# A change to a kernel

A Trainium2 kernel in raw Bass. Each change is traced through the code before it is run; then its result is given, and at the end why.

## The inputs

From the reference program:

~~~python
D_MODEL = 1024
BATCH = 1
SEQ = 256
DEPTH = 1
MEM_LEN = 256
EPS = 1e-6
LRU_WIDTH = 512
LRU_BLOCKS = 8
LRU_BLOCK = LRU_WIDTH // LRU_BLOCKS
CONV_WIDTH = 4
LRU_C = 8.0
MLA_HEADS = 8
QK_NOPE = 64
QK_ROPE = 32
QK_HEAD = QK_NOPE + QK_ROPE
V_DIM = 64
Q_LORA = 256
KV_LORA = 128
MLA_WIDTH = MLA_HEADS * V_DIM
ROPE_THETA = 10000.0
Q_BLOCK = 128
MIX_WIDTH = LRU_WIDTH + MLA_WIDTH
OFF_Y = LRU_WIDTH
OFF_CQ = 2 * LRU_WIDTH
OFF_CKV = OFF_CQ + Q_LORA
OFF_KR = OFF_CKV + KV_LORA
IN_COLS = OFF_KR + QK_ROPE
MEM_HEADS = 4
MEM_HEAD_DIM = 128
MEM_WIDTH = MEM_HEADS * MEM_HEAD_DIM
D_FF = 2816
FFN_CONV = 3
DEPTH_2 = 2
HEAD_DIM = 64
N_ATTN_HEADS = D_MODEL // HEAD_DIM
N_DIFF_HEADS = N_ATTN_HEADS // 4
DIL_GROUPS = ((128, 1), (512, 4), (2048, 16))
HEADS_PER_DIL = (N_ATTN_HEADS - N_DIFF_HEADS) // len(DIL_GROUPS)
N_DIL_HEADS = HEADS_PER_DIL * len(DIL_GROUPS)
DIL_WIDTH = N_DIL_HEADS * HEAD_DIM
DIFF_QK_DIM = HEAD_DIM // 2
DIFF_V_WIDTH = N_DIFF_HEADS * HEAD_DIM
def setup_inputs(seed=0):
    out = dict(first_inputs(seed))
    for name, value in second_inputs(seed + 1).items():
        if name != "x":
            out[name + "_2"] = value
    return out
def setup_inputs(seed=0):
    import zlib
    import numpy as np
    out = dict(_drawn_inputs(seed))
    spreads = {}
    factors = {'lru_b_a': 8.0,
     'lru_b_i': 8.0,
     'mem_attn_norm': 6.776,
     'mem_norm': 3.802,
     'mem_q_norm': 3.429,
     'mem_k_norm': 3.421,
     'ffn_conv_b': 3.707,
     'attn_norm_2': 2.848,
     'dil_q_gain_2': 8.0,
     'dil_k_gain_2': 8.0,
     'diff_q_gain_2': 8.0,
     'diff_k_gain_2': 5.434,
     'diff_lambda_q2_2': 6.539,
     'diff_lambda_k2_2': 2.824,
     'diff_out_gain_2': 24.886,
     'hgrn_norm_2': 33.785,
     'hgrn_out_gain_2': 109.476,
     'ffn_norm_2': 8.0,
     'moe_norm_2': 7.232}
    for name, (base, spread) in spreads.items():
        noise = np.random.default_rng([zlib.crc32(name.encode()), seed]).standard_normal(out[name].shape)
        drawn = base * np.exp(spread * noise) if base else spread * noise
        out[name] = __import__('jax').numpy.asarray(drawn.astype(out[name].dtype))
    for name, factor in factors.items():
        out[name] = (out[name] * factor).astype(out[name].dtype)
    return out
~~~

## The kernel

This version passes the check below. Parts that the changes do not touch are left out, as marked.

~~~python
import math
import numpy as np
import concourse.bass as bass
from concourse import mybir
F32 = mybir.dt.float32
I32 = mybir.dt.int32
U32 = mybir.dt.uint32
ALU = mybir.AluOpType
ACT = mybir.ActivationFunctionType
AX = mybir.AxisListType.X
P = 128
S = 256
WORK = 13312
TT = S // P
D = 1024
KD = D // P
EPS = 1e-6
HALF = 512
UNIT = 2048
RAW = 7
SPLIT = 3
LRU_W = 512
LC = LRU_W // P
Q_LORA, KV_LORA, ROPE = 256, 128, 32
HEADS, NOPE, QK, VD = 8, 64, 96, 64
TAIL = Q_LORA + KV_LORA + ROPE
D_FF = 2816
FT = D_FF // P
# ... lines 29 to 32 left out
NE, FE = 8, 3584
ECH = FE // HALF
E_UNITS = 6 * ECH
# ... lines 36 to 43 left out
CONST, N_CONST = offsets([("ident", P), ("ones", P), ("inv_freq", ROPE // 2), ("reset", S),
                          ("chunk_causal", P), ("tie", NE * NE), ("slot", P), ("before", P), ("dist", 4 * (P + S))])
COLS, N_COLS = offsets([("attn_norm", KD), ("mem_attn_norm", KD), ("mem_norm", KD), ("ffn_norm", KD),
                        ("attn_norm_2", KD), ("ffn_norm_2", KD), ("hgrn_norm_2", KD), ("moe_norm_2", KD),
                        ("q_a_norm", 2), ("kv_a_norm", 1), ("lru_out_norm", LC), ("mla_out_norm", LC),
                        ("mem_q_norm", 1), ("mem_k_norm", 1), ("lru_conv_w", 8 * LC), ("lru_conv_b", 2 * LC),
# ... lines 50 to 56 stand in the diff
F32R = mybir.dt.float32r
UNITS_AT, N_FIXED = offsets([("w_in", 4), ("w_in_tail", 2), ("w_uq", 1), ("w_ukv", 1), ("w_out", 4), ("w_mem_kv", 4),
                             ("w_mem_q", 2), ("w_mem_o", 2), ("w_up", FT), ("w_down", FT // 2), ("attn_w_in", 12),
                             ("attn_w_out", 4), ("ffn_gate_up", FT), ("ffn_w_down", FT // 2), ("hgrn_w_in", 16),
                             ("hgrn_w_out", 4)])
N_UNITS = N_FIXED + NE * E_UNITS
FIRST_RAW = N_FIXED % RAW
assert E_UNITS % RAW == 0 and E_UNITS % SPLIT == 0
EXPERT_ORDER = []
for _c in range(ECH + 1):
    if _c < ECH:
        EXPERT_ORDER += [("gate", _c, 0), ("gate", _c, 1), ("up", _c, 0), ("up", _c, 1)]
    if _c > 0:
        EXPERT_ORDER += [("down", _c - 1, 0), ("down", _c - 1, 1)]
UNIT_OF = {u: j for j, u in enumerate(EXPERT_ORDER)}
DIL_SLOPES = [2.0 ** (-8.0 * (h + 1) / 16) for h in range(16)]
NORMS = ["attn_norm", "mem_attn_norm", "mem_norm", "ffn_norm", "attn_norm_2", "ffn_norm_2", "hgrn_norm_2", "moe_norm_2"]
def build(nc, units_d, consts_d, cols_d, rows_d, moe_gain_d, lru_w_d, x_d, mem_d, pos_d, out_d):
# ... lines 75 to 77 left out
    wh = sb("wh", [SPLIT, UNIT], F32R)
    wl = sb("wl", [SPLIT, UNIT], F32R)
# ... lines 80 to 85 left out
    junk = sb("junk", [HALF])
# ... lines 87 to 90 left out
    small = sb("small", [416])
# ... lines 92 to 95 left out
    ps = nc.alloc_psum_tensor("ps", [P, 8, HALF], F32)
# ... lines 97 to 101 left out
    def area(at, *shape, of=None):
        n = int(np.prod(shape))
        assert at + n <= WORK
        v = (work if of is None else of)[:, at:at + n]
        if len(shape) == 2:
            v = v.rearrange("p (a b) -> p a b", a=shape[0])
        if len(shape) == 3:
            v = v.rearrange("p (a b c) -> p a b c", a=shape[0], b=shape[1])
        return v
    def const(name, n, at=0):
        return consts[:, CONST[name] + at:CONST[name] + at + n]
    def col(name, c, n=1):
        return cols[:, COLS[name] + c:COLS[name] + c + n]
    def row(name, n):
        return rows[:, ROWS[name]:ROWS[name] + n]
# ... lines 117 to 136 left out
    def sem(name):
        shared = place.get(name, (name, 0))[0]
        if shared not in sems:
            sems[shared] = nc.alloc_semaphore(shared)
        return sems[shared]
    def reached(name, value):
        return sem(name), value + place.get(name, (name, 0))[1]
# ... lines 144 to 147 left out
    tail = area(0, TT, TAIL)
# ... lines 149 to 154 left out
    z = xrp.rearrange("p a b -> p (a b)")[:, 0:1024].rearrange("p (a b) -> p a b", a=4)
    root = [hP[:, 4 * d:4 * d + 4, :] for d in range(2)]
    mq = area(832, 2 * HEADS, QK)
    mk = area(2368, 2 * HEADS, QK)
# ... lines 159 to 165 stand in the diff
    lru_w = area(11264, 16, P)
    mem = area(0, TT, D)
    memTh, memTl = area(2048, KD, S, of=work_r), area(10240, KD, S, of=work_r)
    eq, ek, ev = area(4096, TT, HALF), area(5120, TT, HALF), area(6144, TT, HALF)
# ... lines 170 to 184 left out
    state = junk[:, 0:512].rearrange("p (h v) -> p h v", h=4)
# ... lines 186 to 195 left out
    Gw = junk[:, 0:256].rearrange("p (t s) -> p t s", t=TT)
# ... lines 197 to 250 left out
    warm = tiny(1)
    mla_gain = tiny(2)
    sp = {k: tiny(8) for k in ("a", "b", "c", "s", "s2", "p", "out")}
# ... lines 254 to 259 stand in the diff
    attn_ms, attn_std = junk[:, 128:208], junk[:, 208:288]
    rh, rl = sb("rh", [KD * NE], F32R), sb("rl", [KD * NE], F32R)
    alpha = sb("alpha", [2, 24])
    rt = junk[:, 324:404].rearrange("p (i t e) -> p i t e", i=5, t=TT)
    rcmp = [area(12288 + 128 * i, TT * NE * NE) for i in range(2)]
    gates = junk[:, 256:290].rearrange("p (e t) -> p e t", t=TT)
    slots = junk[:, 290:324].rearrange("p (e t) -> p e t", t=TT)
# ... lines 267 to 272 left out
    def counted(ins, name, by=1):
# ... lines 274 to 276 left out
    def _(pe):
        def unit(n):
            pe.wait_ge(sem("lo_made"), n + 1)
            return wh[:, n % SPLIT, :], wl[:, n % SPLIT, :]
        def release(n, name):
            released[n] = reached(name, counts[name])
        def split_product(out, terms, first=True, last=True, ready=None):
            for j, (sh, sl, mh, ml) in enumerate(terms):
# ... lines 285 to 375 left out
        def transposes(stage, blocks, banks, evacuated):
            for g in range(0, len(blocks), 4):
                b = banks[(g // 4) % len(banks)]
                if g // 4 >= len(banks):
                    pe.wait_ge(*reached(evacuated, g // 4 - len(banks) + 1))
                for j, src in enumerate(blocks[g:g + 4]):
                    w = src.shape[-1]
                    ins = nc.tensor.transpose(ps[0:w, b, j * P:(j + 1) * P], src, ident)
                counted(ins, stage)
# ... lines 385 to 420 left out
        w = unit(UNITS_AT["w_ukv"])
        pe.wait_ge(*reached("lru_done", 1))
        for t in range(TT):
            for h in range(2):
                ts, hs = slice(t * P, (t + 1) * P), slice(h * HALF, (h + 1) * HALF)
# ... lines 426 to 434 stand in the diff
        transposes("mla_oT_ps", [xn[:, t, c * P:(c + 1) * P] for c in range(LC) for t in range(TT)], [0, 1], "")
        pe.wait_ge(*reached("mla_oT", LC))
        pe.wait_ge(*reached("lru_outT", 1))
# ... lines 438 to 499 left out
        for half in range(2):
# ... lines 501 to 556 left out
        before = const("before", P)
# ... lines 558 to 562 left out
        pe.sem_inc(sem("unit_used"), 3)
# ... lines 564 to 574 left out
        def experts(first, last):
            with nc.tensor.Fori(first, last) as e:
                def unit_of(what):
                    j = UNIT_OF[what]
                    pe.wait_ge(sem("lo_made"), e * E_UNITS + (N_FIXED + j + 1))
# ... lines 580 to 582 left out
                for c in range(ECH + 1):
                    b = 2 * (c % 2)
                    if c < ECH:
                        if c == 0:
                            pe.wait_ge(sem("bank7_free"), e * 3 + 2)
                        pe.wait_ge(sem("hidden"), e * ECH + (c + 1))
# ... lines 589 to 605 left out
                    if c > 0:
# ... lines 607 to 613 left out
                        pe.wait_ge(sem("expert_hid"), e * ECH + d + 1)
# ... lines 615 to 633 left out
        def transposed(e, c):
            pe.wait_ge(sem("hidden"), e * ECH + (c + 3))
            if c == 0:
                pe.wait_ge(sem("out_added"), (e + 1) * 4)
            else:
                pe.wait_ge(sem("expert_hid"), e * ECH + c)
# ... lines 640 to 664 left out
                sp_.dma_start(rows[:], rows_d.partition_broadcast(P)).then_inc(sem("late_params"), 16)
                sp_.dma_start(consts[:, small_consts:], consts_d[:, small_consts:]).then_inc(sem("late_params"), 16)
# ... lines 667 to 691 left out
    def _(act):
        A = nc.scalar.activation
        made = [0]
        def hi_to(m):
            for n in range(made[0], m):
                act.wait_ge(raw_loaded[n % RAW], 16 * (n // RAW + 1))
                if n >= SPLIT:
                    act.wait_ge(*released[n - SPLIT])
                A(wh[:, n % SPLIT, :], raw[:, n % RAW, :], ACT.Copy).then_inc(sem("hi_made"), 1)
            made[0] = max(made[0], m)
        def norm(name, ahead):
# ... lines 703 to 710 left out
            for t in range(TT):
                if name in NORM_NEEDS:
                    act.wait_ge(*reached("x_ready", NORM_NEEDS[name] - (2 if t == 0 else 0)))
                A(xn[:, t, :], src[:, t, :], ACT.Square, accum_out=ssq[:, 2 * i + t:2 * i + t + 1]).then_inc(sem("norm_ssq"), 1)
# ... lines 715 to 719 left out
            dst = memTh if name == "mem_norm" else hTh
            for c in range(KD):
                act.wait_ge(*reached("norm_transposed", 4 * i + c // 2 + 1))
                A(dst[:, c, :], ps[:, c // 2, (c % 2) * S:(c % 2 + 1) * S], ACT.Identity,
                  scale=col(name, c)).then_inc(sem("norm_hi"), 1)
            hi_to(ahead)
        def sqrt_of(dst, src, ready, done):
            act.wait_ge(*reached(ready, 1))
            A(dst, src, ACT.Sqrt).then_inc(sem(done), 1)
        def attention(stage):
# ... lines 730 to 732 left out
            for i in range(n + 1):
# ... lines 734 to 743 left out
                if j >= 0:
# ... lines 745 to 748 left out
                    A(a["pT"][j % 2][:, 0:u["nk"]], ps[:, 2 + j % 2, 0:u["nk"]], ACT.Copy).then_inc(sem(stage + "_att_probsT"), 1)
        def oT_high(stage, groups):
            for g in range(groups):
                act.wait_ge(*reached(stage + "_oT_ps", g + 1))
                A(hTh[:, 2 * g:2 * g + 2, :], ps[:, g, :].rearrange("p (a b) -> p a b", a=2),
                  ACT.Copy).then_inc(sem(stage + "_oT_hi"), 1)
        norm("attn_norm", 3)
        act.wait_ge(*reached("lam_abs", 1))
        A(sp["b"], sp["a"], ACT.Exp, scale=-1.0).then_inc(sem("lam_exp"), 1)
        for j in range(2 * LC):
            act.wait_ge(*reached("lru_in", j + 1))
            c = j % LC
            dst = xrp[:, c, 3:3 + S] if j < LC else yg[:, c, :]
            A(dst, ps[:, (4 + j) % 8, 0:S], ACT.Copy).then_inc(sem("lru_in_copied"), 1)
            if j % 2 == 1:
                hi_to(j // 2 + 4)
        for t in range(TT):
            act.wait_ge(*tile_of("tail", t))
            A(tail[:, t, :], ps[:, 4 + t, 0:TAIL], ACT.Copy).then_inc(sem("tail_copied"), 1)
        hi_to(UNITS_AT["w_ukv"] + 2)
        for d in range(2):
            for c in range(LC):
                act.wait_ge(*reached("lru_gates", d * LC + c + 1))
                A(ra[d][:, c, :], ps[:, d * 4 + c, 0:S], ACT.Sigmoid, bias=col("lru_b_a", d * LC + c))
                A(ri[d][:, c, :], ps[:, d * 4 + c, S:2 * S], ACT.Sigmoid,
                  bias=col("lru_b_i", d * LC + c)).then_inc(sem("lru_sigmoid"), 1)
        act.wait_ge(*reached("gelu_z", 1))
        A(z, z, ACT.Sigmoid, scale=2.0 * math.sqrt(2.0 / math.pi)).then_inc(sem("gelu_sig"), 1)
        act.wait_ge(*reached("softplus", 1))
        act.wait_ge(*reached("lru_sigmoid", 8))
        for d in range(2):
            for c in range(LC):
                s = sp["out"][:, d * LC + c:d * LC + c + 1]
                A(th[d][:, c, :], ra[d][:, c, :], ACT.Tanh, scale=s).then_inc(sem("lru_tanh"), 1)
        act.wait_ge(*reached("lru_tanh", 8))
        for d in range(2):
            A(root[d], th[d][:], ACT.Ln, scale=-1.0, bias=ones[:, 0:1]).then_inc(sem("lru_ln"), 1)
        for d in range(2):
            act.wait_ge(*reached("lru_ln", d + 1))
            A(root[d], root[d], ACT.Exp, scale=-0.5).then_inc(sem("lru_root"), 1)
        for d in range(2):
            for c in range(LC):
                s = sp["out"][:, d * LC + c:d * LC + c + 1]
                A(ra[d][:, c, :], ra[d][:, c, :], ACT.Exp, scale=s).then_inc(sem("lru_a"), 1)
        for d in range(2):
            act.wait_ge(*reached("lru_ln", 2))
            A(th[d][:], th[d][:], ACT.Sqrt, scale=-2.0).then_inc(sem("lru_mult"), 1)
        act.wait_ge(*reached("lru_gated", 1))
        A(th[0][:], ri[0][:], ACT.Square).then_inc(sem("lru_sq"), 1)
        sqrt_of(ri[1][:, 0, :], ri[1][:, 1, :], "lru_ms", "lru_std")
        for j, (t, a, b) in enumerate(((0, 0, 256), (1, 0, 256), (0, 256, 384), (1, 256, 384))):
# ... lines 800 to 804 left out
            A(junk[:, 0:b - a], tail[:, t, a:b], ACT.Square, accum_out=lat["ssq"][:, j:j + 1]).then_inc(sem("latent_ssq"), 1)
        sqrt_of(lat["std"], lat["ms"], "latent_ms", "latent_std")
        act.wait_ge(*reached("lru_scaled", LC))
        A(hTh[:, 0:LC, :], th[0][:], ACT.Copy).then_inc(sem("lru_hi"), 1)
        act.wait_ge(*reached("latent_transposed", 1))
        for c in range(3):
            g = col("q_a_norm", c) if c < 2 else col("kv_a_norm", 0)
# ... lines 812 to 817 stand in the diff
                  ps[:, 4 + 2 * t + h, 0:384].rearrange("p (a b) -> p a b", a=4), ACT.Copy).then_inc(sem("mla_q_copied"), 1)
        for t in range(TT):
            for h in range(2):
                act.wait_ge(*reached("mla_kv", 2 * t + h + 1))
                kv = ps[:, 2 * t + h, :].rearrange("p (a b) -> p a b", a=4)
# ... lines 823 to 839 stand in the diff
            if t == 0:
                act.wait_ge(*reached("latent_ssq", 4))
            else:
                act.wait_ge(*reached("mla_ssq", 1))
            A(junk[:, 0:HALF], mo[:, t, :], ACT.Square, accum_out=osq["ssq"][:, t:t + 1]).then_inc(sem("mla_ssq"), 1)
        sqrt_of(osq["std"], osq["ms"], "mla_ms", "mla_std")
        for c in range(LC):
            act.wait_ge(*reached("mla_oT_ps", c // 2 + 1))
            A(hTh[:, LC + c, :], ps[:, c // 2, (c % 2) * S:(c % 2) * S + S], ACT.Identity,
              scale=col("mla_out_norm", c)).then_inc(sem("mla_oT_hi"), 1)
        hi_to(UNITS_AT["w_mem_kv"] + 2)
# ... lines 851 to 854 left out
        for j in range(6):
            if j % 2 == 0:
                hi_to(UNITS_AT["w_mem_kv"] + j + 4)
            act.wait_ge(*tile_of("mem_in", j))
            dst = (ek, ev, eq)[j // 2]
            A(dst[:, j % 2, :], ps[:, j, :], ACT.Copy).then_inc(sem("mem_in_copied"), 1)
            if j % 2 == 1:
                hi_to(UNITS_AT["w_mem_kv"] + j + 4)
        for i in range(2):
            act.wait_ge(*reached("mem_head_ms", i + 1))
            A(heads_st[1][:, 32 + 8 * i:40 + 8 * i], heads_st[0][:, 32 + 8 * i:40 + 8 * i],
              ACT.Sqrt).then_inc(sem("mem_head_std"), 1)
        for j in range(8):
            act.wait_ge(*reached("mem_qkT_ps", j // 2 + 1))
            h = j % 4
            A((eqT if j < 4 else ekT)[:, h, :], ps[:, j // 2, (j % 2) * S:(j % 2) * S + S], ACT.Identity,
              scale=col("mem_q_norm" if j < 4 else "mem_k_norm", 0)).then_inc(sem("mem_qkT"), 1)
# ... lines 872 to 875 left out
        for f in range(FT + 2):
            if f < FT:
# ... lines 878 to 880 left out
                for i in range(2):
                    c = f + i * FT
                    ins = A(cv[f % 4][i], ps[:, f % 4, i * S:(i + 1) * S], ACT.Identity,
                            scale=col("ffn_conv_w", 2 * FT + c), bias=col("ffn_conv_b", c))
# ... lines 885 to 890 left out
            if f >= 2:
                j = f - 2
                act.wait_ge(*reached("ffn_product", j + 1))
                A(hidh[:, j, :], sg[j % 4], ACT.Copy).then_inc(sem("ffn_hid_hi"), 1)
# ... lines 895 to 897 left out
        for j in range(6):
            hi_to(UNITS_AT["attn_w_in"] + 2 * j + 4)
            for t in range(TT):
                act.wait_ge(*tile_of("attn_in", 2 * j + t))
                for dst, a, b in pieces:
                    lo, hi = max(a, j * HALF), min(b, (j + 1) * HALF)
# ... lines 904 to 913 left out
        for g in range(8):
            act.wait_ge(*reached("attn_qkT_ps", g + 1))
            dst = [dqT, dqT, dqT, dkT, dkT, dkT, fqT, fkT][g]
            c = 2 * (g % 3) if g < 6 else 0
            gain = ("dil_q_gain_2", "dil_k_gain_2")[g // 3] if g < 6 else ("diff_q_gain_2", "diff_k_gain_2")[g - 6]
            A(dst[:, c:c + 2, :], ps[:, g, :].rearrange("p (a b) -> p a b", a=2), ACT.Identity,
              scale=col(gain, 0)).then_inc(sem("attn_qkT"), 1)
# ... lines 921 to 924 left out
        A(heads_st[1][:, 48:56], heads_st[0][:, 48:56], ACT.Sqrt).then_inc(sem("diff_std"), 1)
# ... lines 926 to 928 left out
        for f in range(FT + 1):
# ... lines 930 to 933 left out
            if f >= 1:
                j = f - 1
                act.wait_ge(*reached("ffn2_gated_read", j + 1))
                A(hidh[:, j, :], sg[j % 4], ACT.Copy).then_inc(sem("ffn2_hid_hi"), 1)
        hi_to(UNITS_AT["hgrn_w_in"] + 2)
        A(rh[:], col("moe_w_router_2", 0, KD * NE), ACT.Copy).then_inc(sem("router_hi"), 1)
        act.wait_ge(*reached("lb_diff", 1))
        A(lbs["lb"], lbs["d"], ACT.Sigmoid)
        A(lbs["one_minus"], lbs["d"], ACT.Sigmoid, scale=-1.0).then_inc(sem("lb"), 1)
        norm("hgrn_norm_2", UNITS_AT["hgrn_w_in"] + 3)
        for g in range(24):
# ... lines 945 to 949 left out
            elif g < 16:
                A(gB[:, g - 8, :], ps[:, g % 8, 0:S], ACT.Sigmoid)
                A(gk[:, g - 8, :], ps[:, g % 8, 0:S], ACT.Sigmoid, scale=-1.0).then_inc(sem("hgrn_in_read"), 1)
            elif g < 20:
                A(gv[:, g % 2, ((g - 16) // 2) * HALF:((g - 16) // 2 + 1) * HALF], ps[:, g % 8, :],
                  ACT.Copy).then_inc(sem("hgrn_in_read"), 1)
# ... lines 956 to 962 left out
        for half in range(2):
# ... lines 964 to 968 left out
            A(gK[:], gD[:], ACT.Exp, scale=-1.0).then_inc(sem("hgrn_eq"), 1)
# ... lines 970 to 974 left out
            for b in range(2):
# ... lines 976 to 978 left out
                A(kstT[:, 2 * b:2 * b + 2, :], ps[:, 1 + b, :].rearrange("p (a c) -> p a c", a=2),
                  ACT.Copy).then_inc(sem("hgrn_keysT_copied"), 1)
            for b in range(2):
                act.wait_ge(*reached("hgrn_o", 16 * (half + 1)))
                for t in range(TT):
                    dst = xn[:, t, (4 * half + 2 * b) * P:(4 * half + 2 * b + 2) * P].rearrange("p (a v) -> p a v", a=2)
# ... lines 985 to 988 left out
        A(heads_st[1][:, 0:16], heads_st[0][:, 0:16], ACT.Sqrt).then_inc(sem("hgrn_std"), 1)
        oT_high("hgrn", 4)
        hi_to(N_FIXED + 2)
        act.wait_ge(*reached("x_ready", X_AFTER["hgrn"]))
        act.dma_start(moe_gain, moe_gain_d.partition_broadcast(P)).then_inc(sem("moe_gain"), 16)
        norm("moe_norm_2", N_FIXED + SPLIT)
        for i in range(2):
            act.wait_ge(sem("tokens_left"), i + 1)
            A(parts[i][:], xn[:], ACT.Copy).then_inc(sem("tokens_part"), 1)
# ... lines 998 to 1000 left out
        def tokens_high(q, e):
            act.wait_ge(sem("bank7_full"), e * 3 + q + 1)
            A(xeh[:, 4 * q:4 * q + 4, :], ps[:, 7, :].rearrange("p (a b) -> p a b", a=4), ACT.Copy).then_inc(sem("tokens_hi"), 1)
        def experts(first, last):
            with nc.scalar.Fori(first, last) as e:
                def hi(j):
                    n = N_FIXED + j
                    act.wait_ge(raw_loaded[n % RAW], e * (16 * E_UNITS // RAW) + 16 * (n // RAW + 1))
                    act.wait_ge(sem("unit_used"), e * E_UNITS + (j + 1))
                    A(wh[:, n % SPLIT, :], raw[:, n % RAW, :], ACT.Copy).then_inc(sem("hi_made"), 1)
                def hidden_high(c):
                    act.wait_ge(sem("hidden_transposed"), e * ECH + c + 1)
                    A(ehh[c % 2][:], ps[:, 6, :].rearrange("p (a b) -> p a b", a=4), ACT.Copy).then_inc(sem("hidden_hi"), 1)
                for q, (what, c, half) in enumerate(EXPERT_ORDER):
                    if what == "up" and half == 1:
                        act.wait_ge(sem("unit_used"), e * E_UNITS + (q + 1 + SPLIT))
                        act.wait_ge(sem("hidden"), e * ECH + (c + 2))
                        A(esg, ps[:, 2 * (c % 2), :], ACT.Sigmoid).then_inc(sem("sigmoid"), 1)
                    if what == "down" and c == ECH - 2 and half == 0:
                        act.wait_ge(sem("bank7_full"), e * 3 + 3)
                        A(GT[:], ps[:, 7, 0:2 * P].rearrange("p (a b) -> p a b", a=2), ACT.Copy).then_inc(sem("bank7_free"), 1)
# ... lines 1022 to 1033 stand in the diff
        experts(0, NE)
        with nc.scalar.If(nc.scalar.value_load(over[0:1, 0:1], min_val=0, max_val=1)):
            experts(NE, 2 * NE)
    @block.vector
    def _(dve):
        V = nc.vector
        steps = [0]
        def step(ins):
            ins.then_inc(sem("vector_step"), 1)
            steps[0] += 1
            dve.wait_ge(*reached("vector_step", steps[0]))
# ... lines 1045 to 1047 left out
        def lo_to(m):
            for n in range(made[0], m):
                dve.wait_ge(sem("hi_made"), n + 1)
                V.tensor_tensor(wl[:, n % SPLIT, :], raw[:, n % RAW, :], wh[:, n % SPLIT, :].bitcast(F32),
                                ALU.subtract).then_inc(sem("lo_made"), 1)
            made[0] = max(made[0], m)
# ... lines 1054 to 1058 left out
        def norm(name, ahead):
# ... lines 1060 to 1062 left out
            V.tensor_scalar(msum[:, 2 * i:2 * i + 2], ssq[:, 2 * i:2 * i + 2], 1.0 / D, EPS, ALU.mult,
                            ALU.add).then_inc(sem("norm_ms"), 1)
            dve.wait_ge(*reached("norm_std", i + 1))
            step(V.reciprocal(rstd[:, 2 * i:2 * i + 2], std[:, 2 * i:2 * i + 2]))
# ... lines 1067 to 1089 left out
        def attention(stage):
# ... lines 1091 to 1093 left out
            for i in range(n + 2):
                if i < n:
# ... lines 1096 to 1099 left out
                    if u["dist"] is None:
                        V.reduce_max(nm, src, AX, negate=True).then_inc(sem(stage + "_att_max"), 1)
                    else:
# ... lines 1103 to 1107 left out
                        V.reduce_max(nm, s, AX, negate=True).then_inc(sem(stage + "_att_max"), 1)
# ... lines 1109 to 1129 left out
        def head_norm(buf, n, w, scratch, ms, stdv, inv, ready, std_sem, std_n, gain, scale):
            sq = scratch[:, 0:n * w].rearrange("p (a b) -> p a b", a=n)
            step(V.tensor_tensor(sq, buf, buf, ALU.mult))
            step(V.tensor_reduce(ms, sq, AX, ALU.add))
            V.tensor_scalar(ms, ms, 1.0 / (w * scale * scale), EPS / (scale * scale), ALU.mult,
                            ALU.add).then_inc(sem(ready), 1)
            dve.wait_ge(*reached(std_sem, std_n))
            step(V.reciprocal(inv, stdv))
            step(V.tensor_tensor(buf, buf, inv.unsqueeze(2).to_broadcast([P, n, w]), ALU.mult))
            if gain is not None:
                step(V.tensor_tensor(buf, buf, gain.unsqueeze(1).to_broadcast([P, n, w]), ALU.mult))
# ... lines 1141 to 1156 left out
        step(V.scalar_tensor_tensor(out=sp["p"], in0=sp["p"], scalar=1.0, in1=sp["s"], op0=ALU.add, op1=ALU.mult))
        step(V.tensor_scalar(sp["c"], sp["c"], 0.0, -8.0, ALU.max, ALU.mult))
        V.scalar_tensor_tensor(out=sp["out"], in0=sp["p"], scalar=-16.0, in1=sp["c"], op0=ALU.mult,
                               op1=ALU.add).then_inc(sem("softplus"), 1)
# ... lines 1161 to 1201 left out
        V.tensor_scalar(ri[1][:, 1, :], ps[:, 0, 0:S], 1.0 / LRU_W, EPS, ALU.mult, ALU.add).then_inc(sem("lru_ms"), 1)
        dve.wait_ge(*reached("lru_std", 1))
        ins = V.reciprocal(ri[1][:, 2, :], ri[1][:, 0, :])
# ... lines 1205 to 1211 left out
        step(V.tensor_scalar(lat["ms"][:, 2:4], lat["ssq"][:, 2:4], 1.0 / KV_LORA, EPS, ALU.mult, ALU.add))
        V.sem_inc(sem("latent_ms"), 1)
        dve.wait_ge(*reached("latent_std", 1))
        step(V.reciprocal(lat["r"], lat["std"]))
        for j, (t, a, b) in enumerate(((0, 0, 256), (1, 0, 256), (0, 256, 384), (1, 256, 384))):
            V.tensor_scalar(cn[:, t, a:b], tail[:, t, a:b], lat["r"][:, j:j + 1], None, ALU.mult).then_inc(sem("latent_normed"), 1)
# ... lines 1218 to 1220 left out
        for c in range(3):
            g = col("q_a_norm", c) if c < 2 else col("kv_a_norm", 0)
# ... lines 1223 to 1227 left out
        for t in range(TT):
            ins = V.tensor_scalar(rope["ang"][:, t, :], const("inv_freq", ROPE // 2), posf[:, t:t + 1], None, ALU.mult)
        step(ins)
        turn = 2.0 * math.pi
        c1 = float(np.float32(np.round(turn * 256) / 256))
        c2 = float(np.float32(np.round((turn - c1) * 2 ** 20) / 2 ** 20))
        c3 = float(np.float32(turn - c1 - c2))
        near = 1.5 * 2.0 ** 23
        def reduced(dst, src):
            step(V.tensor_scalar(rope["k"][:], src, 1.0 / turn, near, ALU.mult, ALU.add))
            step(V.tensor_scalar(rope["k"][:], rope["k"][:], near, None, ALU.subtract))
            for n, cc in enumerate((c1, c2, c3)):
                step(V.scalar_tensor_tensor(out=dst, in0=rope["k"][:], scalar=-cc, in1=(src if n == 0 else dst),
                                            op0=ALU.mult, op1=ALU.add))
            step(V.tensor_scalar(dst, dst, math.pi * (1 - 1e-7), -math.pi * (1 - 1e-7), ALU.min, ALU.max))
        reduced(rope["r"][:], rope["ang"][:])
        V.sem_inc(sem("rope_angle"), 1)
# ... lines 1245 to 1276 stand in the diff
        dve.wait_ge(*reached("mla_std", 1))
        step(V.reciprocal(osq["r"], osq["std"]))
        for t in range(TT):
            V.tensor_scalar(xn[:, t, 0:HALF], mo[:, t, :], osq["r"][:, t:t + 1], None, ALU.mult).then_inc(sem("mla_normed"), 1)
        for c in range(LC):
            dve.wait_ge(*reached("mla_oT_hi", 2 * (c // 2) + 2))
            V.scalar_tensor_tensor(out=hTl[:, LC + c, :], in0=ps[:, c // 2, (c % 2) * S:(c % 2) * S + S],
                                   scalar=col("mla_out_norm", c), in1=hTh[:, LC + c, :].bitcast(F32), op0=ALU.mult,
# ... lines 1285 to 1288 left out
        lo_to(UNITS_AT["w_mem_o"] + 3)
        dve.wait_ge(*reached("mem_in_copied", 6))
        for i, (m, scale) in enumerate(((eq, P ** -0.5), (ek, 1.0))):
            st = [h[:, 32 + 8 * i:40 + 8 * i] for h in heads_st]
            head_norm(m[:].rearrange("p t (h c) -> p (t h) c", h=MEM_HEADS), 8, P, esq[:].rearrange("p a b -> p (a b)"),
                      st[0], st[1], st[2], "mem_head_ms", "mem_head_std", i + 1, None, scale)
            V.sem_inc(sem("mem_heads_normed"), 1)
# ... lines 1296 to 1302 left out
        for f in range(FT + 2):
            if f < FT:
                dve.wait_ge(*reached("ffn_centre", f + 1))
                lo_to(UNITS_AT["w_up"] + f + 4)
# ... lines 1307 to 1327 left out
        def head_squares(i, ready):
            m, h, w, o, scale = lists[i]
            n = TT * h
            buf = m[:].rearrange("p t (h c) -> p (t h) c", h=h)
            sq = dsq[:, 0:n * w].rearrange("p (a b) -> p a b", a=n)
# ... lines 1333 to 1337 left out
        def head_scale(i):
            m, h, w, o, scale = lists[i]
# ... lines 1340 to 1348 left out
        for i in range(2):
            step(V.tensor_tensor(junk[:, 0:32], row(f"diff_lambda_q{i + 1}_2", 32), row(f"diff_lambda_k{i + 1}_2", 32), ALU.mult))
            V.tensor_reduce(lam4[:, i:i + 1], junk[:, 0:32], AX, ALU.add).then_inc(sem("lam_dots"), 1)
# ... lines 1352 to 1374 left out
        V.tensor_tensor(al, a2[:, 0:1].to_broadcast([P, 3, 8]), nm, ALU.subtract).then_inc(sem("alpha_diff"), 1)
# ... lines 1376 to 1389 left out
        st = [h[:, 48:56] for h in heads_st]
        step(V.tensor_reduce(st[0], dsq[:, 0:512].rearrange("p (a b) -> p a b", a=8), AX, ALU.add))
        k2 = (1.0 - LAM_INIT) ** 2
        V.tensor_scalar(st[0], st[0], 1.0 / (64 * k2), EPS / k2, ALU.mult, ALU.add).then_inc(sem("diff_ms"), 1)
# ... lines 1394 to 1413 left out
        V.tensor_tensor(rl[:], col("moe_w_router_2", 0, KD * NE), rh[:].bitcast(F32), ALU.subtract).then_inc(sem("router_lo"), 1)
# ... lines 1415 to 1430 left out
        V.sem_inc(sem("hgrn_forget"), 1)
# ... lines 1432 to 1441 left out
        for half in range(2):
# ... lines 1443 to 1482 left out
        st = [h[:, 0:16] for h in heads_st]
        step(V.tensor_reduce(st[0], sqg, AX, ALU.add))
        V.tensor_scalar(st[0], st[0], 1.0 / P, EPS, ALU.mult, ALU.add).then_inc(sem("hgrn_ms"), 1)
# ... lines 1486 to 1496 left out
        V.tensor_tensor(xn[:], xn[:], moe_gain.unsqueeze(1).to_broadcast([P, TT, D]), ALU.mult).then_inc(sem("tokens_left"), 1)
        L, rank, s1, s2, tmp = (rt[:, i] for i in range(5))
# ... lines 1499 to 1510 left out
        V.sem_inc(sem("selected"), 1)
# ... lines 1512 to 1534 left out
        step(V.scalar_tensor_tensor(out=tmp, in0=tmp, scalar=1.0, in1=sel, op0=ALU.add, op1=ALU.mult))
# ... lines 1536 to 1542 left out
        V.sem_inc(sem("routed"), 1)
# ... lines 1544 to 1547 left out
        V.sem_inc(sem("hidden"), 2)
        V.sem_inc(sem("out_added"), 4)
        V.sem_inc(sem("y_copied"), 2)
        choose(0)
        def tokens_low(q, e):
            dve.wait_ge(sem("tokens_hi"), e * 2 + q + 1)
            V.tensor_tensor(xel[:, 4 * q:4 * q + 4, :], ps[:, 7, :].rearrange("p (a b) -> p a b", a=4),
                            xeh[:, 4 * q:4 * q + 4, :].bitcast(F32), ALU.subtract).then_inc(sem("bank7_free"), 1)
        for q in range(2):
            tokens_low(q, 0)
        def experts(first, last):
            with nc.vector.Fori(first, last) as e:
                def lo(j):
                    n = N_FIXED + j
                    dve.wait_ge(sem("hi_made"), e * E_UNITS + (n + 1))
                    V.tensor_tensor(wl[:, n % SPLIT, :], raw[:, n % RAW, :], wh[:, n % SPLIT, :].bitcast(F32),
                                    ALU.subtract).then_inc(sem("lo_made"), 1)
                def hidden_low(c):
                    dve.wait_ge(sem("hidden_hi"), e * ECH + c + 1)
                    V.tensor_tensor(ehl[c % 2][:], ps[:, 6, :].rearrange("p (a b) -> p a b", a=4),
                                    ehh[c % 2][:].bitcast(F32), ALU.subtract).then_inc(sem("expert_hid"), 1)
                for q, (what, c, half) in enumerate(EXPERT_ORDER):
                    if what == "up" and half == 1:
                        dve.wait_ge(sem("sigmoid"), e * ECH + c + 1)
                        if c >= 2:
                            dve.wait_ge(sem("hidden_transposed"), e * ECH + (c - 1))
# ... lines 1574 to 1580 stand in the diff
                    if q == 12:
                        dve.wait_ge(sem("bank7_full"), e * 3 + 2)
                        for t in range(TT):
                            ins = V.tensor_scalar(Gw[:, t, :], slot, slots[:, bass.ds(e, 1), t], gates[:, bass.ds(e, 1), t],
# ... lines 1585 to 1596 stand in the diff
                    xs = x[:, i // 2, (i % 2) * HALF:(i % 2 + 1) * HALF]
                    V.tensor_tensor(xs, ps[:, (6, 7, 2, 3)[i], :], xs, ALU.add).then_inc(sem("out_added"), 1)
                lo(E_UNITS - 1 + SPLIT)
        experts(0, NE)
# ... lines 1601 to 1604 left out
        V.sem_inc(sem("x_final"), 4)
    block_cm.__exit__(None, None, None)
def constants():
    c = np.zeros((P, N_CONST), np.float32)
    def put(name, v):
        v = np.asarray(v, np.float32).reshape(P, -1)
        c[:, CONST[name]:CONST[name] + v.shape[1]] = v
    p = np.arange(P)
    put("ident", np.eye(P))
    put("ones", np.ones((P, P)))
    put("inv_freq", np.broadcast_to(10000.0 ** (-np.arange(0, ROPE, 2) / ROPE), (P, ROPE // 2)))
    put("reset", np.broadcast_to(np.arange(S) % CHUNK != 0, (P, S)))
    put("chunk_causal", (p[:, None] % CHUNK) <= (p[None, :] % CHUNK))
    put("slot", np.broadcast_to(p, (P, P)))
    put("before", p[:, None] < p[None, :])
    put("tie", np.broadcast_to((np.arange(NE)[None, :] < np.arange(NE)[:, None]).reshape(1, -1), (P, NE * NE)))
    dist = []
    for window, dilation in ((128, 1), (512, 4), (2048, 16), (S, 1)):
        for t in range(TT):
            gap = (t * P + p)[:, None] - np.arange(P * (t + 1))[None, :]
            dist.append(np.where((gap >= 0) & (gap % dilation == 0) & (gap <= window), gap, FAR))
    put("dist", np.concatenate(dist, axis=1))
    return c
def by_feature(v, n):
    return np.moveaxis(np.asarray(v, np.float32).reshape(-1, n, P), 2, 0).reshape(P, -1)
def k_tiles(w):
    k, n = w.shape
    return w.reshape(k // P, P, n).transpose(1, 0, 2).reshape(P, -1)
def lay_out(a):
    f = {k: np.asarray(v) for k, v in a.items()}
    cols = np.zeros((P, N_COLS), np.float32)
    for name in COLS:
        v = f[name]
# ... lines 1638 to 1643 stand in the diff
            m = by_feature(v, n)
        cols[:, COLS[name]:COLS[name] + m.shape[1]] = m
    rows = np.zeros((1, N_ROWS), np.float32)
    for name in ROWS:
        rows[0, ROWS[name]:ROWS[name] + f[name].size] = f[name].reshape(-1)
    units = np.zeros((N_UNITS, P, UNIT), np.float32)
# ... lines 1650 to 1666 left out
    put(U["w_ukv"], k_tiles(f["w_ukv"][0]))
# ... lines 1668 to 1685 left out
        for j, (what, c, half) in enumerate(EXPERT_ORDER):
# ... lines 1687 to 1717 left out
~~~

## The check

Each version is built for the chip and then run in the instruction-level simulator with its race detector on. The run must end, and the outputs must be finite and agree with the reference within bounds. A version can fail by a data race, a semaphore race, a deadlock, NaN or inf, wrong values, a read of memory that it has not written, or a refusal by the build. The simulator fills memory that was never written with NaN and refuses most reads of bytes that still belong to an earlier tile.

## Change 1, to the kernel above

~~~diff
--- before.py
+++ after.py
@@ -50,7 +50,7 @@
                         ("lru_b_a", 2 * LC), ("lru_b_i", 2 * LC), ("lru_lambda", 2 * LC),
                         ("ffn_conv_w", 3 * 2 * FT), ("ffn_conv_b", 2 * FT), ("hgrn_lb_logits_2", 2 * HG_HEADS),
                         ("moe_w_router_2", KD * NE), ("dil_q_gain_2", 1), ("dil_k_gain_2", 1), ("diff_q_gain_2", 1),
-                        ("diff_k_gain_2", 1)])
+                        ("diff_k_gain_2", 1), ("mla_q_norm", 1), ("mla_k_norm", 1)])
 ROWS, N_ROWS = offsets([("mla_q_norm", QK), ("mla_k_norm", QK), ("diff_lambda_q1_2", 32),
                         ("diff_lambda_k1_2", 32), ("diff_lambda_q2_2", 32), ("diff_lambda_k2_2", 32),
                         ("diff_out_gain_2", 64), ("hgrn_out_gain_2", 128)])
@@ -159,7 +159,7 @@
     mv = area(3904, TT, HEADS * VD)
     mqT = area(4928, HEADS, S)
     mkT = area(6976, HEADS, S)
-    msq = area(4928, 2 * HEADS, QK)
+    msq, msk = area(4928, 2 * HEADS, QK), area(6976, 2 * HEADS, QK)
     mo = area(9024, TT, HEADS * VD)
     cn = area(11616, TT, 384)
     cTh, cTl = area(10080, 3, S, of=work_r), area(10848, 3, S, of=work_r)
@@ -254,6 +254,8 @@
     lat = {k: tiny(4) for k in ("ssq", "ms", "std", "r")}
     osq = {k: tiny(2) for k in ("ssq", "ms", "std", "r")}
     heads_st = [sb(f"heads_st{i}", [64]) for i in range(3)]
+    turn_by = [[[junk[:, 256 + 32 * (4 * i + 2 * half + k):288 + 32 * (4 * i + 2 * half + k)].rearrange("p (t c) -> p t c", t=TT)
+                 for k in range(2)] for half in range(2)] for i in range(2)]
     rope = {k: area(13120 + 32 * i, TT, ROPE // 2) for i, k in enumerate(("ang", "k", "r", "sin", "cos", "tmp"))}
     lbs = {k: tiny(8) for k in ("d", "lb", "one_minus")}
     dec = tiny(32)
@@ -426,9 +428,10 @@
                 counted(split_product(ps[:, 2 * t + h, :], [(cTh[:, 2, ts], cTl[:, 2, ts], w[0][:, hs], w[1][:, hs])]),
                         "mla_kv")
         release(UNITS_AT["w_ukv"], "mla_kv")
-        pe.wait_ge(*reached("mla_rotated", 2))
-        transposes("mla_qkT_ps", [m[:, t * HEADS + h, :] for m in (mq, mk) for h in range(HEADS) for t in range(TT)],
-                   range(8), "mla_qkT")
+        for i, m in enumerate((mq, mk)):
+            pe.wait_ge(*reached("mla_rotated", i + 1))
+            transposes("mla_qkT_ps", [m[:, t * HEADS + h, :] for h in range(HEADS) for t in range(TT)],
+                       range(4 * i, 4 * i + 4), "")
         pe.wait_ge(*reached("mla_qkT", 8))
         attention("mla")
         pe.wait_ge(*reached("mla_normed", TT))
@@ -812,6 +815,9 @@
             A(cTh[:, c, :], ps[:, 1 + c // 2, (c % 2) * S:(c % 2) * S + S], ACT.Identity,
               scale=g).then_inc(sem("latent_hi"), 1)
         for t in range(TT):
+            A(mk[:, t * HEADS:(t + 1) * HEADS, NOPE:QK], tail[:, t, 384:416].unsqueeze(1).to_broadcast([P, HEADS, ROPE]),
+              ACT.Copy)
+        for t in range(TT):
             for h in range(2):
                 act.wait_ge(*reached("mla_q", 2 * t + h + 1))
                 A(mq[:, t * HEADS + 4 * h:t * HEADS + 4 * h + 4, :],
@@ -823,17 +829,22 @@
                 A(mk[:, t * HEADS + 4 * h:t * HEADS + 4 * h + 4, 0:NOPE], kv[:, :, 0:NOPE], ACT.Copy)
                 A(mv[:, t, h * 256:(h + 1) * 256].rearrange("p (a b) -> p a b", a=4), kv[:, :, NOPE:NOPE + VD],
                   ACT.Copy).then_inc(sem("mla_kv_copied"), 1)
-        hi_to(UNITS_AT["w_ukv"] + 4)
+        act.wait_ge(*reached("mla_q_copied", 4))
+        A(msq[:], mq[:], ACT.Square).then_inc(sem("mla_squares"), 1)
+        act.wait_ge(*reached("mla_kv_copied", 4))
+        A(msk[:], mk[:], ACT.Square).then_inc(sem("mla_squares"), 1)
         act.wait_ge(*reached("rope_angle", 2))
         A(rope["sin"][:], rope["r"][:], ACT.Sin)
         A(rope["cos"][:], rope["ang"][:], ACT.Sin).then_inc(sem("rope_table"), 1)
         for i in range(2):
             act.wait_ge(*reached("mla_head_ms", i + 1))
             A(heads_st[1][:, 16 * i:16 * i + 16], heads_st[0][:, 16 * i:16 * i + 16], ACT.Sqrt).then_inc(sem("mla_head_std"), 1)
+        hi_to(UNITS_AT["w_ukv"] + 4)
         for g in range(8):
             act.wait_ge(*reached("mla_qkT_ps", g + 1))
             dst = (mqT if g < 4 else mkT)[0:QK, 2 * (g % 4):2 * (g % 4) + 2, :]
-            A(dst, ps[0:QK, g, :].rearrange("p (a b) -> p a b", a=2), ACT.Copy).then_inc(sem("mla_qkT"), 1)
+            A(dst, ps[0:QK, g, :].rearrange("p (a b) -> p a b", a=2), ACT.Identity,
+              scale=mla_gain[0:QK, g // 4:g // 4 + 1]).then_inc(sem("mla_qkT"), 1)
         attention("mla")
         for t in range(TT):
             act.wait_ge(*reached("mla_att_out", 16))
@@ -1022,12 +1033,13 @@
                     if q == E_UNITS - 1:
                         act.wait_ge(sem("unit_used"), e * E_UNITS + (E_UNITS + SPLIT))
                         A(y_e[:, 0:HALF], ps[:, 4, :], ACT.Copy).then_inc(sem("y_copied"), 1)
+                    if what == "down" and c == ECH - 2 and half == 1:
+                        tokens_high(0, e + 1)
+                        hidden_high(ECH - 1)
                     hi(q + SPLIT)
                     if what == "gate" and half == 1 and c > 0:
                         hidden_high(c - 1)
                     if what == "down" and c == ECH - 2 and half == 1:
-                        tokens_high(0, e + 1)
-                        hidden_high(ECH - 1)
                         tokens_high(1, e + 1)
         for q in range(2):
             tokens_high(q, 0)
@@ -1245,32 +1257,43 @@
         step(V.tensor_scalar(rope["tmp"][:], rope["r"][:], math.pi / 2, None, ALU.add))
         reduced(rope["ang"][:], rope["tmp"][:])
         V.sem_inc(sem("rope_angle"), 1)
-        dve.wait_ge(*reached("mla_q_copied", 4))
         dve.wait_ge(*reached("late_params", 32))
-        dve.wait_ge(*reached("mla_kv_copied", 4))
-        lo_to(UNITS_AT["w_ukv"] + 4)
-        for t in range(TT):
-            ins = V.tensor_copy(mk[:, t * HEADS:(t + 1) * HEADS, NOPE:QK],
-                                tail[:, t, 384:416].unsqueeze(1).to_broadcast([P, HEADS, ROPE]))
+        step(V.memset(mla_gain[:], 1.0))
+        for i, name in enumerate(("mla_q_norm", "mla_k_norm")):
+            ins = V.tensor_copy(mla_gain[0:NOPE, i:i + 1], col(name, 0)[0:NOPE])
         step(ins)
-        msq_flat = msq[:].rearrange("p a b -> p (a b)")
-        for i, (m, gain, scale) in enumerate(((mq, "mla_q_norm", QK ** -0.5), (mk, "mla_k_norm", 1.0))):
+        H2 = ROPE // 2
+        dve.wait_ge(*reached("rope_table", 1))
+        for i, name in enumerate(("mla_q_norm", "mla_k_norm")):
+            for half in range(2):
+                g = row(name, QK)[:, NOPE + half * H2:NOPE + (half + 1) * H2].unsqueeze(1).to_broadcast([P, TT, H2])
+                V.tensor_tensor(turn_by[i][half][0], rope["cos"][:], g, ALU.mult)
+                ins = V.tensor_tensor(turn_by[i][half][1], rope["sin"][:], g, ALU.mult)
+        step(ins)
+        for i, (m, sq, scale) in enumerate(((mq, msq, QK ** -0.5), (mk, msk, 1.0))):
             st = [h[:, 16 * i:16 * i + 16] for h in heads_st]
-            head_norm(m, 16, QK, msq_flat, st[0], st[1], st[2], "mla_head_ms", "mla_head_std", i + 1, row(gain, QK), scale)
-            dve.wait_ge(*reached("rope_table", 1))
-            H2 = ROPE // 2
+            dve.wait_ge(*reached("mla_squares", i + 1))
+            step(V.tensor_reduce(st[0], sq[:], AX, ALU.add))
+            V.tensor_scalar(st[0], st[0], 1.0 / (QK * scale * scale), EPS / (scale * scale), ALU.mult,
+                            ALU.add).then_inc(sem("mla_head_ms"), 1)
+        for i, (m, sq) in enumerate(((mq, msq), (mk, msk))):
+            st = [h[:, 16 * i:16 * i + 16] for h in heads_st]
+            dve.wait_ge(*reached("mla_head_std", i + 1))
+            step(V.reciprocal(st[2], st[1]))
+            step(V.tensor_tensor(m[:], m[:], st[2].unsqueeze(2).to_broadcast([P, 2 * HEADS, QK]), ALU.mult))
             m4 = m.rearrange("p (t h) c -> p t h c", t=TT)
             t1, t2 = m4[:, :, :, NOPE:NOPE + H2], m4[:, :, :, NOPE + H2:QK]
-            cosb = rope["cos"][:].unsqueeze(2).to_broadcast([P, TT, HEADS, H2])
-            sinb = rope["sin"][:].unsqueeze(2).to_broadcast([P, TT, HEADS, H2])
-            tmp = [msq_flat[:, 256 * j:256 * j + 256].rearrange("p (t h c) -> p t h c", t=TT, h=HEADS) for j in range(4)]
-            V.tensor_tensor(tmp[0], t1, cosb, ALU.mult)
-            V.tensor_tensor(tmp[1], t2, sinb, ALU.mult)
-            V.tensor_tensor(tmp[2], t1, sinb, ALU.mult)
-            step(V.tensor_tensor(tmp[3], t2, cosb, ALU.mult))
+            flat = sq[:].rearrange("p a b -> p (a b)")
+            tmp = [flat[:, 256 * j:256 * j + 256].rearrange("p (t h c) -> p t h c", t=TT, h=HEADS) for j in range(4)]
+            (cos1, sin1), (cos2, sin2) = [[v.unsqueeze(2).to_broadcast([P, TT, HEADS, H2]) for v in pair]
+                                          for pair in turn_by[i]]
+            V.tensor_tensor(tmp[0], t1, cos1, ALU.mult)
+            V.tensor_tensor(tmp[1], t2, sin2, ALU.mult)
+            V.tensor_tensor(tmp[2], t1, sin1, ALU.mult)
+            step(V.tensor_tensor(tmp[3], t2, cos2, ALU.mult))
             V.tensor_tensor(t1, tmp[0], tmp[1], ALU.subtract)
-            step(V.tensor_tensor(t2, tmp[2], tmp[3], ALU.add))
-            V.sem_inc(sem("mla_rotated"), 1)
+            V.tensor_tensor(t2, tmp[2], tmp[3], ALU.add).then_inc(sem("mla_rotated"), 1)
+        lo_to(UNITS_AT["w_ukv"] + 4)
         attention("mla")
         dve.wait_ge(*reached("mla_ssq", TT))
         V.tensor_scalar(osq["ms"], osq["ssq"], 1.0 / HALF, EPS, ALU.mult, ALU.add).then_inc(sem("mla_ms"), 1)
@@ -1574,7 +1597,11 @@
                         V.tensor_tensor(eh[c % 2], esg, ps[:, 2 * (c % 2), :], ALU.mult).then_inc(sem("silu"), 1)
                         dve.wait_ge(sem("silu"), e * ECH + c + 1)
                         V.tensor_tensor(eh[c % 2], eh[c % 2], ps[:, 2 * (c % 2) + 1, :], ALU.mult).then_inc(sem("hidden"), 1)
-                    if q < E_UNITS - 1:
+                    if what == "down" and c == ECH - 2 and half == 1:
+                        tokens_low(0, e + 1)
+                        hidden_low(ECH - 1)
+                        tokens_low(1, e + 1)
+                    if q < E_UNITS - 2:
                         lo(q + SPLIT)
                     if what == "gate" and half == 1 and c > 0:
                         hidden_low(c - 1)
@@ -1585,12 +1612,9 @@
                                                   ALU.is_equal, ALU.mult)
                         ins.then_inc(sem("weighted"), 1)
                         choose(e + 1)
-                    if what == "down" and c == ECH - 2 and half == 1:
-                        tokens_low(0, e + 1)
-                        hidden_low(ECH - 1)
-                        tokens_low(1, e + 1)
                 dve.wait_ge(sem("unit_used"), e * E_UNITS + (E_UNITS + SPLIT))
                 V.tensor_copy(y_e[:, HALF:D], ps[:, 5, :]).then_inc(sem("y_copied"), 1)
+                lo(E_UNITS - 2 + SPLIT)
                 dve.wait_ge(sem("out_added"), (e + 1) * 4)
                 for i in range(4):
                     dve.wait_ge(sem("out_change"), e * 4 + (i + 1))
@@ -1638,6 +1662,8 @@
         n = {"ffn_conv_w": 2 * FT, "ffn_conv_b": 2 * FT}.get(name, max(1, v.shape[-1] // P))
         if name in ("dil_q_gain_2", "dil_k_gain_2", "diff_q_gain_2", "diff_k_gain_2"):
             m = np.tile(v.reshape(-1), P // v.size)[:, None]
+        elif name in ("mla_q_norm", "mla_k_norm"):
+            m = np.pad(v.reshape(-1), (0, P - v.size))[:, None]
         elif name == "moe_w_router_2":
             m = k_tiles(v[0])
         else:
~~~

### Trace

1. Hunks in order.
   - COLS gains two one-column entries; ROWS is unchanged.
   - `msk` is added at work columns 6976..8512.
   - `turn_by` is added in junk 256..512.
   - PE splits the q/k transposes over banks 0-3 and 4-7.
   - ACT copies the rope key into `mk` early.
   - ACT squares `mq` and `mk` (new semaphore `mla_squares`), moves `hi_to(UNITS_AT["w_ukv"] + 4)` later, and evacuates with `scale=mla_gain`.
   - The ACT expert loop moves `tokens_high(0)` and `hidden_high(6)` before `hi(42)`.
   - DVE builds `mla_gain` and the turn tables, reduces both square buffers, then normalises and rotates. `lo_to` moves later.
   - The DVE expert loop moves the token and hidden lows before `lo(42)`, and `lo(43)` after the y copy.
   - `lay_out` pads the two gains.

2. Host side. `mla_q_norm` has 96 values; `np.pad(v.reshape(-1), (0, P - v.size))[:, None]` gives [128,1], written at its own column. The same name in ROWS is a separate dict, so `row(name, QK)` still finds its 96 values. N_COLS grows by 2, 8 bytes per partition.

3. Arithmetic. The old order was norm, gain, rotate. Now columns 0..63 get their gain after the transpose, as a per-partition scale from `mla_gain[0:QK, g // 4]`: g 0..3 is q, 4..7 is k. Partitions 64..95 hold 1.0 from the memset. Columns 64..95 get it through the tables: t1' = t1·(cos·g1) − t2·(sin·g2) and t2' = t1·(sin·g1) + t2·(cos·g2). `turn_by[i][half]` holds cos·g_half and sin·g_half, and the unpacking `(cos1, sin1), (cos2, sin2)` matches. The mean uses 1/(QK·scale²) and EPS/scale², as `head_norm` did. Values agree.

4. Shapes. `turn_by` slices start at 256 + 32·(4i+2half+k); the last is 480..512, inside junk[512]. Each is [P,2,16], and unsqueeze(2) broadcasts to [P,2,8,16]. Four `tmp` blocks take 1024 of 1536 columns in `sq`. The ACT scale operand is [96,1] against a 96-partition input.

5. Can someone else hit junk 256..512? The ACT latent squares write `junk[:, 0:b - a]`, at most 0..256. The full-width square `junk[:, 0:HALF]` comes after `mla_att_out` reaches 16, which follows attention and hence both rotations. Other visible junk uses are later stages.

6. Is `mk` complete before it is squared? ACT writes columns 64..96 early and 0..64 in the kv loop, then waits `mla_kv_copied` 4. Its queue is strict FIFO, and that increment is on a later instruction. The PSUM page says engine updates fire on completion. `mq` is guarded by `mla_q_copied` 4. The removed DVE waits for both are replaced by `mla_squares` 1 and 2, behind those same counts.

7. Does the early rope copy overwrite live LRU data? It writes inside 2368..3904 before the kv wait, while earlier `mk` writes came after PE's `lru_done`. ACT has already passed `latent_transposed`, after DVE's `latent_normed`, and its own `lru_hi` read of `th[0]`. If a DVE read of `th[0]` stands among the left-out 1218-1220, and `th[0]` were in that range, nothing visible would order it. The areas of `th`, `ri` and `yg` are left out, so this stays open without showing a fault. The source, `tail`, was read by DVE for `cn` before that wait, so it is complete.

8. Overlay of the squares. `msq` is 4928..6464 in `mqT` (4928..6976); `msk` is 6976..8512 in `mkT` (6976..9024). The squares come after the ACT kv loop, which waits `mla_kv`, behind `lru_done`. ACT writes `mqT` after `mla_qkT_ps` 1, behind `mla_rotated` 1, and DVE has then finished with `msq`. DVE may still use `msk`, disjoint from `mqT`. `mkT` writes wait for counts 5..8, behind `mla_rotated` 2. No overlap is live.

9. PSUM. q transposes go to banks 0..3, last read by the kv copies. `mla_rotated` 1 follows DVE's wait for `mla_squares` 2, behind `mla_kv_copied` 4. Banks 4..7 were freed by `mla_q_copied` 4. Four groups on four banks never reach the `evacuated` wait, so the empty name is unused. ACT reads 0..3 while PE writes 4..7, different banks. Block order h then t still fills [2,256] per bank.

10. DVE dependences. memset is stepped before the partial copy, the copies are stepped, and the table products end in `step(ins)`. The reduce is stepped before the in-place scalar. Norm is stepped before rotate, and the fourth product's step covers the other three. The unstepped final adds touch `m` and `sq` of i=0; i=1 uses other buffers. ACT's read of `mla_gain` is ordered through PE's wait on `mla_rotated`.

11. Deadlock in MLA? ACT: squares, wait `rope_angle` 2, tables, two roots, `hi_to(11)`, evacuations. DVE: angles, wait `rope_table`, squares, both `mla_head_ms`, `mla_head_std` 1 and 2, rotations, then `lo_to(11)`. ACT reaches its `hi_to` needing nothing of the rotations, and units 9 and 10 wait on released units up to w_ukv, freed by `mla_kv`. PE transposes need no unit. No cycle. `place` is left out; `mla_squares` is produced only by ACT, in order.

12. Expert order with ECH 7: units 38,39 are down 5 and 40,41 down 6. At q=39 ACT runs tokens_high(0), hidden_high(6), hi(42), tokens_high(1). hi(42) waits `unit_used` e·42+43, meaning unit 39 used with the initial 3. Did that wait protect `xeh`? Its readers end at unit 37. hi(41) at q=38 already waits for unit 38, after 37 on PE, and lo(41) passes this to DVE before `xel` is written. `ehh[0]` was last read by units 32 and 33. Bank 7's GT copy is at q=38, earlier on ACT.

13. Progress there. DVE waits tokens_hi second after ACT's hi(42), which needs unit 39; lo(39) was made at q=36. Units 40 and 41 have lows from q=37 and 38, so PE finishes them without lo(42). DVE then makes lo(42), copies y, makes lo(43), and ends with lo(44). hi(43) and hi(44) wait only for units 40 and 41.

14. Count: q 0..39 gives lo(3..42), plus 43 and 44, 42 per trip in ascending order; first, middle and last trips are alike. Next trip's hi(3) waits for its unit 0, whose low (42) exists. PE's gather placement is left out, but ACT and DVE keep their relative token order.

15. Forecast: no fault is shown. The riskiest new access is the early `mk` rope write, whose ordering against LRU reads rests on lines left out. The `msk` write is closed by the ACT wait on `mla_kv`. A pass is expected, with a data race as the residual risk.

Verdict before the run: it passes the check (chance of passing: 83 in 100).

### Result

The version passed the check.

## Why change 1 passed

A near version failed with a data race:

~~~text
RaceCondition: Single-core race (core 0)
WRITE(small) without proper synchronization with prior op WRITE(small) which is DVE instruction #126, but this WRITE is only synchronized with DVE instructions through #125.
Prior Instruction I-10013 : DVE Memset wait:S[late_params]>=32 out=[dt.float32@small_set+265:[[416, 128], [1, 2]]] mode=Const constant=1065353216 
Current Instruction I-10014 : DVE TensorCopy out=[dt.float32@small_set+265:[[416, 64], [1, 1]]] in=[dt.float32@cols_set+401:[[403, 64], [1, 1]]] 
~~~

From that version to this one:

~~~diff
--- before.py
+++ after.py
@@ -1259,5 +1259,5 @@
         V.sem_inc(sem("rope_angle"), 1)
         dve.wait_ge(*reached("late_params", 32))
-        V.memset(mla_gain[:], 1.0)
+        step(V.memset(mla_gain[:], 1.0))
         for i, name in enumerate(("mla_q_norm", "mla_k_norm")):
             ins = V.tensor_copy(mla_gain[0:NOPE, i:i + 1], col(name, 0)[0:NOPE])
~~~

The place most easily broken is `mla_gain`. DVE fills both columns on 128 partitions with 1.0, then `V.tensor_copy(mla_gain[0:NOPE, i:i + 1], ...)` overwrites partitions 0 to 63. The two writes overlap, so their order decides whether the gains survive. The passing version has `step(V.memset(mla_gain[:], 1.0))`: it increments `vector_step` on the memset and makes DVE wait for that count before the first copy.

The near version had the bare `V.memset(mla_gain[:], 1.0)`. Its message names I-10013, the Memset at `small_set+265` with shape [128] by [2], and I-10014, the TensorCopy at the same address on 64 partitions. The copy was synchronized only through DVE instruction #125, and the memset is #126. The message supplies the rule for these two VectorE writes: the overlapping write needs a wait that covers the earlier one, and queue order does not count.

The skill page on VectorE says the DRAIN does not make a same-engine read-after-write safe. It gives no measurement for two writes, so harm on a chip is not run and stays unclear.

The later reader is ACT's `scale=mla_gain[0:QK, g // 4:g // 4 + 1]`. It is ordered behind the copies by `step(ins)`, then `mla_rotated`, PE's wait and `mla_qkT_ps`.

The trace in hindsight. The forecast was right. Step 10 decided it: "memset is stepped before the partial copy" is exactly the line that the near version lacks. One step is false. Step 13 says hi(43) and hi(44) "wait only for units 40 and 41"; each `hi(j)` also waits on `raw_loaded[n % RAW]`, though this opens no cycle in the printed code. Step 7 rested on left-out lines (the areas of `th`, `ri` and `yg`) and left the early `mk` write open; the pass settles that no race was reported there in the simulator. Steps 11 and 14 leaned on left-out `place` and PE token code; the run ended, so no deadlock was met. Step 15 ranked the `mk` write riskiest, while the near run shows the memset pair as the tight spot.

To carry over. When a change fills a whole VectorE buffer with a constant and then overwrites part of it on the same engine, check that a semaphore wait that covers the fill, or an explicit drain, stands before the first overlapping write, since the checker does not accept queue order.
